# A change to a kernel

A Trainium2 kernel in raw Bass. Each change is traced through the code before it is run; then its result is given, and at the end why.

## The inputs

From the reference program:

~~~python
D_MODEL = 2048
BATCH = 1
SEQ = 256
DEPTH = 2
DEC_BATCH = 8
DEC_SEQ = 1
PAST_LEN = 2048
PAGE_SIZE = 128
N_A_LAYERS = DEPTH // 2
N_B_LAYERS = DEPTH - N_A_LAYERS
DN_HEAD_DIM = 128
DN_QK_HEADS = D_MODEL // 128
DN_V_HEADS = 2 * DN_QK_HEADS
DN_KEY_DIM = DN_QK_HEADS * DN_HEAD_DIM
DN_VAL_DIM = DN_V_HEADS * DN_HEAD_DIM
DN_CONV_DIM = 2 * DN_KEY_DIM + DN_VAL_DIM
DN_CONV_W = 4
DN_CHUNK = 64
DN_IN_DIM = DN_CONV_DIM + DN_VAL_DIM + 2 * DN_V_HEADS
SWA_HEAD_DIM = 64
SWA_HEADS = D_MODEL // SWA_HEAD_DIM
SWA_KV_HEADS = SWA_HEADS // 8
SWA_GROUP = SWA_HEADS // SWA_KV_HEADS
SWA_Q_DIM = SWA_HEADS * SWA_HEAD_DIM
SWA_KV_DIM = SWA_KV_HEADS * SWA_HEAD_DIM
WINDOW = 128
ATTN_SCALE = SWA_HEAD_DIM ** -0.5
REL_BUCKETS = 32
REL_MAX_DIST = 128
D_FF = -(-8 * D_MODEL // (3 * 256)) * 256
EPS = 1e-6
kernel_name = 'yoco_gated_deltanet_swa_sink_step'
_drawn_inputs = setup_inputs
def setup_inputs(seed: int = 0) -> dict:
    key = jax.random.key(seed)
    ks = jax.random.split(key, 24)
    def nrm(k, shape, scale):
        return jax.random.normal(k, shape, jnp.float32) * scale
    D = D_MODEL
    dt = jnp.exp(jax.random.uniform(ks[11], (N_A_LAYERS, DN_V_HEADS), jnp.float32,
                                    minval=math.log(1e-3), maxval=math.log(1e-1)))
    return {
        'x_prompt': nrm(ks[0], (BATCH, SEQ, D), 1.0),
        'x_sample': nrm(ks[1], (DEC_BATCH, DEC_SEQ, D), 1.0),
        'state_delta': nrm(ks[2], (N_A_LAYERS, DEC_BATCH, DN_V_HEADS, DN_HEAD_DIM, DN_HEAD_DIM), 0.05),
        'state_conv': nrm(ks[3], (N_A_LAYERS, DEC_BATCH, DN_CONV_W - 1, DN_CONV_DIM), 1.0),
        'cache_k_win': nrm(ks[4], (DEC_BATCH, WINDOW, SWA_KV_HEADS, SWA_HEAD_DIM), 1.0),
        'cache_v_win': nrm(ks[5], (DEC_BATCH, WINDOW, SWA_KV_HEADS, SWA_HEAD_DIM), 1.0),
        'norm_mix': 1.0 + nrm(ks[6], (DEPTH, D), 0.05),
        'norm_ffn': 1.0 + nrm(ks[7], (DEPTH, D), 0.05),
        'w_in_a': nrm(ks[8], (N_A_LAYERS, D, DN_IN_DIM), D ** -0.5),
        'conv_w_a': nrm(ks[9], (N_A_LAYERS, DN_CONV_W, DN_CONV_DIM), DN_CONV_W ** -0.5),
        'a_log': jnp.log(jax.random.uniform(ks[10], (N_A_LAYERS, DN_V_HEADS), jnp.float32, minval=1.0, maxval=16.0)),
        'dt_bias': dt + jnp.log(-jnp.expm1(-dt)),
        'gnorm_a': 1.0 + nrm(ks[12], (N_A_LAYERS, DN_HEAD_DIM), 0.05),
        'w_out_a': nrm(ks[13], (N_A_LAYERS, DN_VAL_DIM, D), DN_VAL_DIM ** -0.5),
        'norm_kv': 1.0 + nrm(ks[14], (D,), 0.05),
        'w_kv': nrm(ks[15], (D, 2 * SWA_KV_DIM), D ** -0.5),
        'w_q_b': nrm(ks[16], (N_B_LAYERS, D, SWA_Q_DIM), D ** -0.5),
        'w_o_b': nrm(ks[17], (N_B_LAYERS, SWA_Q_DIM, D), SWA_Q_DIM ** -0.5),
        'sinks': nrm(ks[18], (N_B_LAYERS, SWA_HEADS), 0.5),
        'rel_bias': nrm(ks[19], (REL_BUCKETS, SWA_HEADS), 0.5),
        'w_gate_up': nrm(ks[20], (DEPTH, D, 2 * D_FF), D ** -0.5),
        'w_down': nrm(ks[21], (DEPTH, D_FF, D), D_FF ** -0.5),
        'norm_final': 1.0 + nrm(ks[22], (D,), 0.05),
    }
def setup_inputs(seed=0):
    import zlib
    import numpy as np
    out = dict(_drawn_inputs(seed))
    spreads = {}
    factors = {'sinks': 6.522}
    for name, (base, spread) in spreads.items():
        noise = np.random.default_rng([zlib.crc32(name.encode()), seed]).standard_normal(out[name].shape)
        drawn = base * np.exp(spread * noise) if base else spread * noise
        out[name] = __import__('jax').numpy.asarray(drawn.astype(out[name].dtype))
    for name, factor in factors.items():
        out[name] = (out[name] * factor).astype(out[name].dtype)
    return out
~~~

## The kernel

This version passes the check below. Parts that the changes do not touch are left out, as marked.

~~~python
from contextlib import ExitStack
import concourse.bass as bass
import numpy as np
from concourse import mybir
ALU = mybir.AluOpType
ACT = mybir.ActivationFunctionType
AX = mybir.AxisListType
F32 = mybir.dt.float32
F32R = mybir.dt.float32r
ds = bass.ds
P = 128
HP = P // 2
# ... lines 13 to 22 left out
SEL = 8
NSEL = 2 * SEL + 8
def shape_constants():
# ... lines 26 to 28 left out
    same = lambda m: row // m == col // m
# ... lines 30 to 44 left out
    part, r = np.where(y < SEL, y // 2, -1), y % 2
    token = row // 32 + 4 * r == np.arange(SEL)[None, :]
    first = [np.where(r == k, (part == 0) * 1.0 - (part == 1) + (part == 2), 0.0) for k in range(2)]
    rest = [1.0 * ((r == k) & (part == 1)) for k in range(2)]
    c = np.concatenate([c, token & (part == 0), token & (part == 3), *first, *rest,
                        1.0 * ((part == 0) | (part == 1)) - (part == 2), part == 2, part == 3, part != 3
                        ], axis=1).astype(np.float32)
    return np.ascontiguousarray(c), np.ascontiguousarray(np.concatenate([onehot, floor], axis=1))
def yoco_step(nc, x_prompt, x_sample, state_delta, state_conv, cache_k, cache_v, norm_mix, norm_ffn,
# ... lines 54 to 57 left out
    NP = x_prompt.shape[1]
    NB = x_sample.shape[0]
    T = NP + NB
# ... lines 61 to 67 left out
    KV = cache_k.shape[2]
    HD = cache_k.shape[3]
    NBLK = NP // P
    QS = float(P) ** -0.5
    ATT = float(HD) ** -0.5
    assert NB == SEL and NP == 2 * CHUNK and VH == 32 and T * 4 <= 2048
# ... lines 74 to 97 left out
    gc_dram = nc.dram_tensor("gc_spread", [VH, NP], F32, kind="Internal").ap()
# ... lines 99 to 101 left out
    with ctx:
# ... lines 103 to 108 left out
        bank = lower + [upper[:, i, :] for i in range(4)]
# ... lines 110 to 130 left out
        norm_h = sb("norm_h", [P, 2, T])
        dl = ExitStack()
        with dl:
# ... lines 134 to 142 left out
            gc_rows = sd("gc_rows", [VH, NP])
            setup = ExitStack()
            with setup:
# ... lines 146 to 164 left out
                x_rows = su("x_rows", [P, NBLK, D])
            tail = ExitStack()
            with tail:
# ... lines 168 to 180 left out
                gcb = st_("gcb", [P, 2, NP])
# ... lines 182 to 194 left out
                vn = st_("vn", [P, 2, P])
                vn2 = st_("vn2", [P, 2, P])
                S1 = st_("S1", [P, 2, P])
                S2 = st_("S2", [P, 2, P])
                s_dec = st_("s_dec", [P, 2, NB, P])
                strow = st_("strow", [4 * (3 + NB), P])
                crow = st_("crow", [P, 4, 3 + NB])
                kmask = st_("kmask", [P, 2, P], F32R)
                dec_dr = st_("dec_dr", [P, 2, P], F32R)
                kq_diag = st_("kq_diag", [P, 2 * (P + 1)])
                q_sq = st_("q_sq", [P, T])
                ones_r = st_("ones_r", [P, P], F32R)
                floor = st_("floor", [P, P])
                k_hl = st_("k_hl", [P, 2, T], F32R)
                kv_pad = st_("kv_pad", [P, 3, P])
                dec_qk = st_("dec_qk", [P, NB])
                dec_sel = st_("dec_sel", [P, 2, NB])
                sc_g = st_("sc_g", [P, 4])
                sc_b = st_("sc_b", [P, 4])
                sc_n = st_("sc_n", [P, 2])
                sc_e = st_("sc_e", [P, 4])
                sc_eg = st_("sc_eg", [P, 2, NB])
                sc_eb = st_("sc_eb", [P, 2, 3])
                sqn, oT, rhs, UF, Fm = norm_sq, norm_h, vn, NT, Xm
                vv = cacc[:, 2:4, :]
                dec_k = Pa[:, 0:2, :].rearrange("p a n -> p (a n)")
                dec_d = Pb[:, :, :].rearrange("p (h a) n -> p h (a n)", h=2)
        low = ExitStack()
        with low:
            a_hi = sb("a_hi", [P, FT, T], F32R, low)
            a_lo = sb("a_lo", [P, FT, T], F32R, low)
            x_res = sb("x_res", [P, KT, T], F32, low)
            f_pair = sb("f_pair", [P, 4, T], F32, low)
            f_gate, f_h = f_pair[:, 0:2, :], f_pair[:, 2:4, :]
            f_sq = sb("f_sq", [P, 4, T], F32, low)
            part = sb("part", [P, 4, T], F32, low)
            k_t = sb("k_t", [P, NB, 2, P], F32, low)
            scores_sb = sb("scores", [P, 2, 2, 3 * WINDOW], F32, low)
        att = ExitStack()
        with att:
            def sa(name, shape, dt=F32):
                return sb(name, shape, dt, att)
            ao_hi = sa("ao_hi", [P, KT, T], F32R)
# ... lines 238 to 245 stand in the diff
            k_win = sa("k_win", [P, NB, KV, HD])
            v_win = sa("v_win", [P, NB, KV, HD])
            smx = sa("smx", [P, 2, 2, 2])
            snm = sa("snm", [P, 2, 2, 2])
            ssum = sa("ssum", [P, 2, 2, 2])
            ses = sa("ses", [P, 2, 2, 2])
            srec = sa("srec", [P, 2, 2, 2])
            bias_d = sa("bias_d", [P, KV, WINDOW])
            sink_d = sa("sink_d", [P, KV])
            q_dec = sa("q_dec", [P, NB, QP])
            sdc = sa("sdc", [P, 2, WINDOW])
            dstat = sa("dstat", [P, 5, 2])
            pdT = sa("pdT", [P, NB, 4, 2])
# ... lines 259 to 264 stand in the diff
        with fin:
            y_tok = sb("y_tok", [P, NBLK, D], F32, fin)
            y_dec = sb("y_dec", [P, P], F32, fin)
            y_root = sb("y_root", [P, 2 + NB], F32, fin)
            y_gd = sb("y_gd", [P, NB, KT], F32, fin)
        w_landed = [sem(f"w_landed{i}") for i in range(RAW)]
        hi_ready = sem("hi_ready")
        lo_ready = sem("lo_ready")
        w_used = sem("w_used")
        masks_in_s = sem("masks_landed")
        ident_in = sem("ident_landed")
        gains_in = sem("gains_landed")
        taps_in = sem("taps_landed")
        prev_in = sem("conv_state_landed")
        x_in = [sem(f"x_landed{i}") for i in range(5)]
        x_turned = sem("x_turned")
        x_copied = sem("x_copied")
        x_squared = sem("x_squared")
        x_half = sem("x_half")
        x_part = sem("x_part")
        aux_turned = sem("aux_turned")
        aux_copied = sem("aux_copied")
        prev_turned = sem("conv_state_turned")
        prev_copied = sem("conv_state_copied")
        prev_dve = sem("prev_dve")
        consts_set = sem("consts_set")
        pads_set = sem("pads_set")
        ba_pe = sem("ba_pe")
        ba_act = sem("ba_act")
        ba_dve = sem("ba_dve")
        tables_done = sem("tables_done")
        norm_added = sem("norm_added")
        norm_ln = sem("norm_ln")
        norm_rstd = sem("norm_rstd")
        norm_scaled = sem("norm_scaled")
        norm_hi = sem("norm_hi")
        norm_lo = sem("norm_lo")
        unit_squared = sem("unit_squared")
        part_half = sem("part_half")
        part_ready = sem("part_ready")
        unit_hi = sem("unit_hi")
        unit_lo = sem("unit_lo")
        gate_scaled = sem("gate_scaled")
        f_mult = sem("f_mult")
# ... lines 309 to 381 left out
        k_out = sem("k_out")
# ... lines 383 to 387 left out
        key_last = sem("key_last")
# ... lines 389 to 441 left out
        def tiles(pe, c, tl, part=None, cut=6, ends=None, own=False):
# ... lines 443 to 455 left out
            if part in (None, 0):
                pe.wait_ge(hi_ready, 4 * q + (s + 1))
            for t, bk, xh, xl, first, last in tl if part is None or own else tl[:cut] if part == 0 else tl[cut:]:
                nc.tensor.matmul(bank[bk][:, 0:T], high(t), xh, start=first, stop=False)
                nc.tensor.matmul(bank[bk][:, 0:T], high(t), xl, start=False, stop=False)
            if own or part != 0:
# ... lines 462 to 464 left out
            if part != 0:
# ... lines 466 to 510 left out
        def first_scale(dve, j):
            after(dve, norm_lo, j - 1)
            for t in (2 * j, 2 * j + 1):
                m = nc.vector.scalar_tensor_tensor((norm_h, norm_sq)[j % 2][:, t % 2, :], x_first[:, t, :],
                                                   gains[:, t:t + 1], rstd[:, :], ALU.mult, ALU.mult)
            m.then_inc(norm_scaled, 1)
        def first_hi(act, j):
            act.wait_ge(norm_scaled, j + 1)
            nc.scalar.activation(h_hi[:, 2 * j:2 * j + 2, :], (norm_h, norm_sq)[j % 2][:, :, :], ACT.Copy
                                 ).then_inc(norm_hi, 1)
        def first_lo(dve, j):
            dve.wait_ge(norm_hi, j + 1)
            nc.vector.tensor_tensor(h_lo[:, 2 * j:2 * j + 2, :], (norm_h, norm_sq)[j % 2][:, :, :],
# ... lines 524 to 528 left out
        def part_unit(dve, k, n):
            dve.wait_ge(unit_squared, n + (4 * k + 1))
            nc.vector.tensor_tensor(f_sq[:, 0:2, :], f_sq[:, 0:2, :], f_sq[:, 2:4, :], ALU.add).then_inc(part_half, 1)
            if n == 0 or k == 3:
                dve.wait_ge(part_half, 7 * k + n + 1)
                nc.vector.tensor_tensor(part[:, n:n + 1, :], f_sq[:, 0:1, :], f_sq[:, 1:2, :], ALU.add
                                        ).then_inc(part_ready, 1)
            else:
# ... lines 537 to 539 left out
                nc.vector.tensor_tensor(part[:, 0:1, :], part[:, 0:1, :], f_sq[:, 0:1, :], ALU.add).then_inc(part_ready, 1)
        def norm_pe(pe, which, bk):
# ... lines 542 to 544 left out
            nc.tensor.matmul(bank[bk][:, 0:T], ones, part[:, 0, :], start=True, stop=True).then_inc(norm_added, 1)
# ... lines 546 to 556 left out
            for t in range(4 * n, 4 * n + 4):
                m = nc.scalar.activation(gained(which)[0][:, t, :], x_res[:, t, :], ACT.Copy, scale=gains[:, g + t:g + t + 1])
            m.then_inc(unit_hi, 1)
        def lo_unit(dve, which, n):
            g = GAIN[which] * KT
            hi, lo = gained(which)
            dve.wait_ge(unit_hi, split_count(which, n))
            for t in range(4 * n, 4 * n + 4):
                m = nc.vector.scalar_tensor_tensor(lo[:, t, :], x_res[:, t, :], gains[:, g + t:g + t + 1],
                                                   hi[:, t, :].bitcast(F32), ALU.mult, ALU.subtract)
            m.then_inc(unit_lo, 1)
        BEFORE = ["ffn0", "mix1", "ffn1", "final"]
        def unit_act(act, k, n, slot):
            last = k == 1 and n == 3
            if slot == 0 and k < 3:
                hi_unit(act, "kv" if last else BEFORE[k], n)
            elif slot == 1:
                square_unit(act, k, n)
            elif slot == 2 and k == 3:
                act.wait_ge(unit_squared, 12 + n + 1)
                for t in range(4 * n, 4 * n + 4):
                    m = nc.scalar.activation(x_res[:, t, :], x_res[:, t, :], ACT.Copy, scale=gains[:, 5 * KT + t:5 * KT + t + 1])
                m.then_inc(unit_hi, 1)
            elif slot == 2 and last:
                hi_unit(act, "mix1", 3)
        def unit_dve(dve, k, n, slot):
            last = k == 1 and n == 3
            if slot == 1 and k < 3:
                lo_unit(dve, "kv" if last else BEFORE[k], n)
            elif slot == 2:
                part_unit(dve, k, n)
            elif slot == 3 and last:
                lo_unit(dve, "mix1", 3)
        def pool_after_delta(pool):
            pool.wait_ge(head_done, GROUPS)
            pool.wait_ge(s_stored, 32 * GROUPS)
            pool.wait_ge(prompt_state_stored, 16 * GROUPS)
            pool.wait_ge(st_stored, 128 * GROUPS)
            pool.wait_ge(x_spilled, 16)
            for u in range(4):
                if u:
                    pool.wait_ge(x_back, 16 * u)
                    pool.wait_ge(w_used, C_OUT + UNIT["out"] * u + 4)
                tiles_u = slice(4 * u * T, 4 * (u + 1) * T)
# ... lines 601 to 606 stand in the diff
            pool.wait_ge(vwin_in, 32)
            pool.dma_start(v_win[WINDOW - 1:WINDOW, :, :, :], newtok[:, 1, :].rearrange("b (k d) -> b k d", k=KV)
                           ).then_inc(vrow_in, 16)
            for o_, dst in enumerate((kwin_s, vwin_s)):
                pool.dma_start(dst[:, WINDOW - 1, :, :].rearrange("b k d -> b (k d)"), newtok[:, o_, :]
                               ).then_inc(stored, 16)
            pool.dma_start(kwin_p[0].rearrange("w k d -> w (k d)"), ktw[:, :]).then_inc(stored, 16)
            pool.dma_start(vwin_p[0], vtk[:, 1, :, :]).then_inc(stored, 16)
        def act_after_delta(act):
            def columns(base, per, k, last=False, done=0):
                for j in range(done, 4 * per):
                    u, slot = divmod(j, per)
                    if not (last and j == 4 * per - 1):
                        split_hi(act, chunk(base, RAW, 0, j + 1))
                    if k in (1, 3) and j == 0:
                        silu(k // 2, FT // 2 - 1)
                    elif k in (1, 3) and j == 2:
                        hidden_hi(k // 2, FT // 2 - 1)
                    if u:
                        unit_act(act, k, u - 1, slot)
                    if k == 3 and u == 0 and slot == 3:
                        nc.scalar.preload_act_table_set("natural_log_exp_and_others")
                    if k == 1 and u == 3 and 17 <= slot < 20:
                        hi_unit(act, "kv", slot - 17)
            def silu(l, n):
                act.wait_ge(gate_scaled, n + (FT // 2 * l + 1))
                nc.scalar.activation(f_gate[:, :, :], f_gate[:, :, :], ACT.Silu).then_inc(f_silued, 1)
            def hidden_hi(l, n):
                act.wait_ge(f_mult, n + (FT // 2 * l + 1))
                nc.scalar.activation(a_hi[:, ds(2 * n, 2), :], f_h[:, :, :], ACT.Copy).then_inc(f_hi, 1)
            def ffn(l):
                per = UNIT["gu"]
                def once(i, first=False):
                    for j in range(2 * per):
                        split_hi(act, chunk(C_GU[l], 2 * per, i, j + 1))
                        if first and j < 3:
                            unit_act(act, 2 * l, 3, j)
                        elif first and j == 5:
                            norm_act(act, f"ffn{l}", 4)
                        elif j == 0:
                            silu(l, 2 * i - 1)
                        elif j == 2:
                            hidden_hi(l, 2 * i - 1)
                        elif j == per:
                            silu(l, 2 * i)
                        elif j == per + 2:
                            hidden_hi(l, 2 * i)
                once(0, True)
                with act.Fori(1, FT // 4) as i:
                    once(i)
                columns(C_DOWN[l], UNIT["down"], 2 * l + 1, last=l == 1)
            columns(C_OUT, UNIT["out"], 0, done=14)
            ffn(0)
            for j in range(UNIT["kv"]):
                split_hi(act, chunk(C_KV, RAW, 0, j + 1))
                unit_act(act, 1, 3, j)
                if j == 5:
                    norm_act(act, "kv", 4)
                    act.wait_ge(norm_rstd, 3)
                    nc.scalar.activation(rs_dec[:, :, :], bc(rstd[:, NP:T], 2, QP), ACT.Copy).then_inc(rows_spread, 1)
            def columns_out():
                act.wait_ge(cols_turned, 1)
                nc.scalar.activation(rs_col[:, 0:2], bank[5][:, 0:2 * P:P], ACT.Copy, scale=ATT).then_inc(cols_out, 1)
# ... lines 670 to 679 stand in the diff
                if n == 0:
                    m = nc.scalar.activation(newtok, bank[4][0:NB, :].rearrange("p (j n) -> p j n", j=2), ACT.Copy)
                elif n == 1:
                    m = nc.scalar.activation(ktw[:, :], bank[5][:, 0:2 * P], ACT.Copy)
                elif n == 2:
                    m = nc.scalar.activation(vtk[:, 1, :, :], halves(bank[5][:, 2 * P:4 * P]), ACT.Copy)
                elif n == 3:
                    m = nc.scalar.activation(vtk[:, 0, :, :], halves(bank[0][:, 0:2 * P]), ACT.Copy)
                else:
                    b = 2 * (n - 4)
                    src = bank[(1, 4, 5, 0)[n - 4]][:, :].rearrange("p (b r n) -> p b r n", b=2, r=2)
                    m = nc.scalar.activation(k_t[:, b:b + 2, :, 0:WINDOW - 1], src[:, :, :, 0:WINDOW - 1], ACT.Copy)
                m.then_inc(t_copied, 1)
            def query_out(i):
                act.wait_ge(w_used, C_Q + 4 * (i + 1))
                for n in range(2):
                    m = nc.scalar.activation(qT[:, 2 * i + n, :], bank[(2 * (i % 2) if i else 6) + n][:, 0:T], ACT.Copy)
                m.then_inc(u_read, 1)
            def decode_queries(kv):
                act.wait_ge(u_read, U_Q + 2 * kv + 2)
                after(act, d_s, kv)
                e = HD * (kv % 2)
                for h in range(2):
                    nc.scalar.activation(q_dec[e:e + HD, :, h:8:2].rearrange("p b t -> p t b"),
                                         qT[HD * h:HD * (h + 1), 4 * kv:4 * kv + 4, NP:T], ACT.Copy).then_inc(d_q, 1)
            def exponentials(g, p):
                act.wait_ge(p_max, 7 * g + 6)
                for k in range(2):
                    for h in range(2):
                        s = score(2 * g + p)[:, h, 0:256] if k == 0 else score(2 * g + p)[:, h, 256:384]
                        nc.scalar.activation(s, s, ACT.Exp, bias=snm[:, p, k, h:h + 1],
                                             accum_out=ssum[:, p, k, h:h + 1]).then_inc(p_exp, 1)
                if p == 0:
                    act.wait_ge(p_max, 7 * g + 7)
                    nc.scalar.activation(ses[:, :, :, :], ses[:, :, :, :], ACT.Exp).then_inc(p_exp, 1)
            def turned_out(n):
                act.wait_ge(p_turn, n + 1)
                after(act, p_o, n)
                nc.scalar.activation(pT[:, 0:4, :], bank[6][:, :], ACT.Copy).then_inc(p_copy, 1)
                nc.scalar.activation(pT[:, 4:6, :], bank[7][:, 0:2 * P], ACT.Copy).then_inc(p_copy, 1)
            def heads_hi(n):
                act.wait_ge(p_o, n + 1)
                nc.scalar.activation(ao_hi[:, n, 0:NP], bank[7][:, 2 * P:4 * P], ACT.Copy).then_inc(p_hi, 1)
            def decode_exp(kv):
                act.wait_ge(d_soft, 6 * kv + 5)
                for k in range(2):
                    nc.scalar.activation(sdc[:, k, :], sdc[:, k, :], ACT.Exp, bias=dstat[:, 1, k:k + 1],
                                         accum_out=dstat[:, 3, k:k + 1]).then_inc(d_exp, 1)
                act.wait_ge(d_soft, 6 * kv + 6)
                nc.scalar.activation(dstat[:, 2, :], dstat[:, 2, :], ACT.Exp).then_inc(d_exp, 1)
            def decode_probs_out(kv):
                act.wait_ge(d_back, kv + 1)
                after(act, d_o, kv)
                nc.scalar.activation(pdT[:, :, :, :].rearrange("p b t h -> p b (t h)"),
                                     bank[4][:, 0:2 * P].rearrange("p (b n) -> p b n", b=NB)[:, :, 0:8], ACT.Copy
                                     ).then_inc(d_pT, 1)
            def decode_hi(kv):
                act.wait_ge(d_o, kv + 1)
                nc.scalar.activation(ao_hi[:, 4 * kv:4 * kv + 4, NP:T], bank[5][:, 0:4 * NB], ACT.Copy).then_inc(d_hi, 1)
            for i in range(10):
                kv, odd = (i - 2) // 2, i % 2
                for j in range(4):
                    if j == 0 and 1 <= i <= 8:
                        query_out(i - 1)
                    split_hi(act, chunk(C_Q, RAW, 0, 4 * i + j + 1))
                    if i == 0:
                        if j == 0:
                            columns_out()
                            kv_out()
                        for n in ((), (0, 1, 2, 3), (4, 5), (6, 7))[j]:
                            tokens_out(n)
                        continue
                    if j == 0:
                        if i >= 2 and not odd:
                            decode_queries(kv)
                        elif i >= 3:
                            decode_exp(kv)
                        if i >= 2:
                            turned_out(2 * (i - 2))
                    elif j == 1:
                        if i == 9:
                            heads_hi(2 * (i - 2))
                            decode_probs_out(kv)
                            decode_hi(kv)
                            turned_out(2 * (i - 2) + 1)
                        elif i >= 2:
                            heads_hi(2 * (i - 2))
                    elif j == 2:
                        if i == 9:
                            heads_hi(2 * (i - 2) + 1)
                            continue
                        if i >= 2:
                            turned_out(2 * (i - 2) + 1)
                        exponentials(i - 1, 0)
                        if i >= 3 and odd:
                            decode_probs_out(kv)
                    elif i < 9:
                        if odd and i >= 3:
                            decode_hi(kv)
                        if i >= 2:
                            heads_hi(2 * (i - 2) + 1)
                        exponentials(i - 1, 1)
            columns(C_O, UNIT["o"], 2, done=8)
            act.wait_ge(stored, 16 * 5)
            ffn(1)
            act.wait_ge(part_ready, 15)
            for n in range(4):
                act.wait_ge(u_read, U_DOWN[1] + 4 + n)
                nc.scalar.activation(f_sq[:, n, :], x_res[:, KT - 4 + n, :], ACT.Square).then_inc(unit_squared, 1)
            for c in range(3):
                act.wait_ge(norm_added, 5 + c)
                n = 1 if c < 2 else NB
                nc.scalar.activation(y_root[:, c:c + n], bank[c][:, 0:n], ACT.Ln, bias=bias_c[:, 0:1], scale=1.0 / D
                                     ).then_inc(norm_ln, 1)
# ... lines 794 to 796 left out
            for i in range(0, KT // 2, 2):
                act.wait_ge(y_turned, i + 1 + (i > 5))
                for b in range(NBLK):
# ... lines 800 to 809 left out
        def pe_after_delta(pe):
# ... lines 811 to 847 left out
                        ends=y_part if l == 1 else None)
            columns(C_OUT, UNIT["out"], U_OUT, o_hi, o_lo, at_end=(head_done, GROUPS), done=12)
            ffn(0)
            for j in range(UNIT["kv"]):
                if j == 0:
                    pe.wait_ge(u_read, U_KV - 1)
                elif j == 5:
                    norm_pe(pe, "kv", 4)
                if j % 2 == 0:
                    pe.wait_ge(unit_lo, split_count("kv", j // 2))
                tiles(pe, chunk(C_KV, RAW, 0, j),
                      [(4 * kk + n, n, ao_hi[:, 2 * j + kk, :], ao_lo[:, 2 * j + kk, :], 2 * j + kk == 0,
                        2 * j + kk == KT - 1) for kk in range(2) for n in range(4)])
            def tokens(h):
                if h == 0:
                    pe.wait_ge(rows_spread, 1)
                    for b in range(2):
                        nc.tensor.transpose(bank[5][:, b * P:(b + 1) * P], rstd[:, b * P:(b + 1) * P], ident)
                    for k in range(2):
                        m = nc.tensor.transpose(bank[5][:, (2 + k) * P:(3 + k) * P], rs_dec[:, 4 * k:4 * k + 4, :], ident)
                    m.then_inc(cols_turned, 1)
                elif h == 2:
                    pe.wait_ge(u_read, U_Q)
                    for j in range(4):
                        m = nc.tensor.transpose(bank[4][0:NB, j * P:(j + 1) * P], kvT[:, j, NP:T], ident)
                elif h == 3:
                    pe.wait_ge(cols_out, 2)
                    for j in range(4):
                        m = nc.tensor.transpose(bank[5][:, j * P:(j + 1) * P], kvT[:, j, P:2 * P], ident)
                    m.then_inc(t_turned, 1)
                    for j in range(2):
                        m = nc.tensor.transpose(bank[0][:, j * P:(j + 1) * P], kvT[:, 2 + j, 0:P], ident)
                elif h >= 4:
                    b = 2 * (h - 4)
                    if h == 4:
                        pe.wait_ge(kwin_in, 32)
                    else:
                        pe.wait_ge(t_copied, (0, 1, 3, 4)[h - 4])
                    w = WINDOW - 1
                    for n in range(4):
                        m = nc.tensor.transpose(bank[(1, 4, 5, 0)[h - 4]][:, n * P:n * P + w],
                                                k_win[0:w, b + n // 2, 2 * (n % 2):2 * (n % 2) + 2, :], ident[0:w, 0:w])
                if h >= 2:
# ... lines 891 to 910 stand in the diff
                pe.wait_ge(p_norm, 2 * n + 2)
                after(pe, p_copy, 2 * n)
                for h in range(2):
                    for kb in range(2):
                        nc.tensor.transpose(bank[6][:, (2 * h + kb) * P:(2 * h + kb + 1) * P],
                                            score(n)[:, h, kb * P:(kb + 1) * P], ident)
                after(pe, p_lo, n)
                for h in range(2):
                    m = nc.tensor.transpose(bank[7][:, h * P:(h + 1) * P], score(n)[:, h, 2 * P:3 * P], ident)
                m.then_inc(p_turn, 1)
# ... lines 921 to 934 stand in the diff
                pe.wait_ge(d_q, 2 * kv + 2)
                pe.wait_ge(key_last, 2)
                r = slice(HD * (kv % 2), HD * (kv % 2 + 1))
                for k in range(2):
                    for c in range(4):
                        b = 4 * k + c
                        m = nc.tensor.matmul(bank[4][QP * c:QP * (c + 1), k * P:(k + 1) * P], q_dec[r, b, :],
                                             k_t[r, b, kv // 2, :], start=True, stop=True,
                                             tile_position=(HD * (kv % 2), QP * c))
                m.then_inc(d_s, 1)
            def decode_back(kv):
                pe.wait_ge(p_add, min(16 * kv + 24, 64))
                pe.wait_ge(d_norm, 3 * kv + 3)
                for k in range(2):
                    m = nc.tensor.transpose(bank[4][:, k * P:(k + 1) * P], sdc[:, k, :], ident)
                m.then_inc(d_back, 1)
            def decode_values(kv):
                pe.wait_ge(d_pT, kv + 1)
                pe.wait_ge(vwin_in, 32)
                pe.wait_ge(vrow_in, 16)
                out = bank[5][:, 0:4 * NB].rearrange("p (t b) -> p t b", b=NB)
                for b in range(NB):
                    for h in range(2):
                        m = nc.tensor.matmul(out[HD * h:HD * (h + 1), :, b], v_win[:, b, kv, :], pdT[:, b, :, h],
                                             start=True, stop=True)
                m.then_inc(d_o, 1)
            def attention(i, h):
                kv, odd, n = (i - 2) // 2, i % 2, 2 * (i - 2)
                if i == 0:
                    tokens(h)
                elif i == 9:
                    if h == 0:
                        turn_probs(n)
                    elif h == 1:
                        values(n)
                    elif h == 2:
                        decode_back(kv)
                    elif h == 3:
                        decode_values(kv)
                        turn_probs(n + 1)
                    elif h == 4:
                        values(n + 1)
                elif h == 0 and i >= 2:
                    turn_probs(n)
                elif h == 1:
                    scores(n + 2)
                elif h == 2 and i >= 2:
                    values(n)
# ... lines 983 to 1024 left out
            def turn_pair(i):
                for b in range(NBLK):
# ... lines 1027 to 1030 left out
            def token_sums(squares, first, last):
                for c in range(3):
# ... lines 1033 to 1035 left out
                    else:
                        m = nc.tensor.matmul(bank[c][:, 0:NB], ones, squares[:, NP:T], start=first, stop=last)
# ... lines 1038 to 1041 left out
            token_sums(part[:, 0, :], True, False)
# ... lines 1043 to 1077 left out
        def decay_rows_in(eng, G):
            after(eng, et_exp, 3 * G)
            eng.wait_ge(masks_in_s, 16)
            eng.dma_start(gcb[:, :, :], gc_dram[ds(2 * G, 2), :].unsqueeze(0).broadcast_to([P, 2, NP])
# ... lines 1082 to 1088 left out
        def _(sp):
# ... lines 1090 to 1095 left out
            for j in range(4):
                if j < 2:
                    load(sp, first_chunk(j), w_in_v[:, 4 * j:4 * j + 4, ds(0, P)], w_in_v[:, 4 * j:4 * j + 4, ds(D, P)])
                elif j == 2:
# ... lines 1100 to 1103 left out
                    load(sp, first_ba(0), *rows2(w_in_v, 0, 8, slice(w_in_n - P, w_in_n)))
# ... lines 1105 to 1113 left out
            def group_weights(g, first=False, second=False, cached=False):
                for j in range(2 if first else 0, 12):
# ... lines 1116 to 1120 left out
                    if first and j == 3:
                        load(sp, first_ba(1), *rows2(w_in_v, 8, 8, slice(w_in_n - P, w_in_n)))
# ... lines 1123 to 1157 left out
            def small_attention_loads():
# ... lines 1159 to 1161 left out
                for k in range(KV):
# ... lines 1163 to 1165 left out
                    sp.dma_start(sink_d[:, k:k + 1], each).then_inc(dec_bias_in, 16)
            for j in range(2 * UNIT["out"]):
                u, k = divmod(j, UNIT["out"])
                load(sp, chunk(C_OUT, RAW, 0, j), *rows2(w_out_v, 2 * k, 2, slice(u * 512, u * 512 + 512)))
# ... lines 1170 to 1179 left out
            for j in range(2 * UNIT["out"], 4 * UNIT["out"]):
                u, k = divmod(j, UNIT["out"])
                load(sp, chunk(C_OUT, RAW, 0, j), *rows2(w_out_v, 2 * k, 2, slice(u * 512, u * 512 + 512)))
            ffn_weights(0)
            for j in range(UNIT["kv"]):
                load(sp, chunk(C_KV, RAW, 0, j), *rows2(w_kv_v, 2 * j, 2, slice(0, 512)))
# ... lines 1186 to 1196 left out
            for i in range(8):
                for j in range(4):
                    load(sp, chunk(C_Q, RAW, 0, 4 * i + j), *rows2(w_q_v, 4 * j, 4, slice(256 * i, 256 * (i + 1))))
# ... lines 1200 to 1216 left out
        def _(pool):
# ... lines 1218 to 1230 left out
            def cached_rows(g):
                after(pool, silu_done, 2 * g)
                after(pool, dec_padded, 5 * g)
                pool.tensor_copy(cacc[:, :, NP:T], prevconv[:, ds(g, 1), :, :]).then_inc(pool_prev, 1)
# ... lines 1235 to 1248 left out
            def first_inverse(G):
                pool.wait_ge(inv_dve, 15 * G + 1)
                pool.tensor_tensor(Um[:, 0:2, :], bc(ident_h, 1, 2), PaT[:, 0:2, :], ALU.subtract).then_inc(um_ready, 1)
                for b in range(2):
                    at, to = slice(HP * b, HP * (b + 1)), slice(HP * (1 - b), HP * (2 - b))
# ... lines 1254 to 1257 left out
            def decode_pads(G):
# ... lines 1259 to 1264 left out
                k, q = qk[:, 1, NP:T], qk[:, 0, NP:T]
# ... lines 1266 to 1270 left out
                for h in range(2):
                    pool.tensor_copy(thrice(1 + h), three(vv[:, h, NP:T])).then_inc(dec_padded, 1)
            def first_turn():
# ... lines 1274 to 1278 left out
                pool.dma_start(gcb[:, :, :], gc_dram[0:2, :].unsqueeze(0).broadcast_to([P, 2, NP])).then_inc(gc_first, 16)
# ... lines 1280 to 1307 left out
        def _(act):
# ... lines 1309 to 1320 left out
            nc.scalar.activation(x_first[:, :, NP:T].rearrange("p t b -> p b t"),
                                 bank[6][:, 0:P].rearrange("p (b t) -> p b t", b=NB), ACT.Copy).then_inc(x_copied, 1)
            for t in range(KT):
                act.wait_ge(x_turned, t + 2)
                nc.scalar.activation(x_first[:, t, 0:NP], bank[t % 4][:, 0:NP], ACT.Copy).then_inc(x_copied, 1)
# ... lines 1326 to 1360 left out
            def write_gates(n):
# ... lines 1362 to 1375 left out
                elif n == 3:
                    act.wait_ge(ba_pe, 3)
                    nc.scalar.activation(gc_rows[:, :], bank[5][0:VH, 0:NP], ACT.Copy).then_inc(ba_act, 1)
# ... lines 1379 to 1389 left out
            def unit_copy(g, u, odd):
# ... lines 1391 to 1407 left out
                nc.scalar.activation(crow[:, 2 * u:2 * u + 2, :], craw[:, 2 * u:2 * u + 2, NP:NP + 3 + NB], ACT.Copy)
# ... lines 1409 to 1413 left out
                for t in (2 * u, 2 * u + 1):
                    nc.scalar.activation(cacc[:, t, 0:NP], craw[:, t, 0:NP], ACT.Copy,
# ... lines 1416 to 1430 left out
            def decode_out(G):
                act.wait_ge(dec_pe, 3 * G + 3)
                nc.scalar.activation(oT[:, :, NP:T], B[1][:, 0:2 * NB].rearrange("p (h b) -> p h b", h=2),
# ... lines 1434 to 1457 left out
            def step(G, n):
# ... lines 1459 to 1478 left out
                elif n == 7:
                    act.wait_ge(inv_pe, 12 * G + 6)
                    nc.scalar.activation(twos(Um), pair23, ACT.Copy).then_inc(inv_act, 1)
                    for b in range(2):
                        at, to = slice(HP * b, HP * (b + 1)), slice(HP * (1 - b), HP * (2 - b))
                        m = nc.scalar.activation(Us[to, :, :], pair23[at, 1, :].rearrange("p (m n) -> p m n", m=2), ACT.Copy)
                    m.then_inc(inv_act, 1)
                elif n == 11:
                    act.wait_ge(inv_pe, 12 * G + 9)
                    for b in range(2):
                        at = slice(HP * b, HP * (b + 1))
# ... lines 1490 to 1511 left out
                elif n == 19:
# ... lines 1513 to 1516 left out
                    nc.scalar.activation(oT[:, :, 0:NP], B[2][:, :].rearrange("p (h n) -> p h n", h=2),
# ... lines 1518 to 1607 left out
        def _(pe):
            pe.wait_ge(ident_in, 32)
            nc.tensor.transpose(bank[6][:, 0:P], x_rows_d[:, :], ident).then_inc(x_turned, 1)
            for t in range(KT):
# ... lines 1612 to 1614 left out
                for b in range(NBLK):
# ... lines 1616 to 1666 left out
            def block(b):
                return slice(HP * b, HP * (b + 1))
            def quarter(b, half_):
                at = HP * b + QP * half_
                return slice(at, at + QP)
# ... lines 1672 to 1683 left out
            def step(G, n):
# ... lines 1685 to 1774 left out
                elif n == 15:
# ... lines 1776 to 1783 left out
                    nc.tensor.matmul(B[0][:, 3 * P:3 * P + NB], kv_pad[:, 0, :], qk[:, 0, NP:T], start=True,
                                     stop=True).then_inc(dec_pe, 1)
                elif n == 16:
                    pe.wait_ge(seq_dve, 7 * G + 1)
                    for h in range(2):
                        m = nc.tensor.matmul(B[2][:, h * NP:h * NP + P], vn[:, h, :], intraT[:, 2 * h, :],
# ... lines 1790 to 1814 left out
                elif n == 19:
                    pe.wait_ge(seq_dve, 7 * G + 5)
                    pe.wait_ge(qdec_ready, G + 1)
                    for h in range(2):
                        out = B[2][:, h * NP + P:(h + 1) * NP]
# ... lines 1820 to 1830 left out
                elif n == 21:
# ... lines 1832 to 1835 left out
                    for r in range(2):
                        for c in range(4):
                            at = slice(32 * c, 32 * c + 32)
# ... lines 1839 to 1920 left out
        def _(dve):
# ... lines 1922 to 1935 left out
            for t, sel in enumerate((slice(0, KT), slice(KT, 2 * KT), slice(2 * KT, CT, 2), slice(2 * KT + 1, CT, 2))):
# ... lines 1937 to 1962 left out
            def write_gates(n):
# ... lines 1964 to 1974 left out
                elif n == 1:
# ... lines 1976 to 1981 left out
                    tt(dexp[:, :, :], bc(ba[:, 6, NP:T], 1, VH), eye, ALU.mult).then_inc(ba_dve, 1)
                    dve.wait_ge(consts_set, 3)
                    for q_, src in ((0, 6), (1, 1)):
                        nc.vector.tensor_copy(gb_pad[:, q_, :].rearrange("p (c y) -> p c y", c=4)[:, :, 0:NB].rearrange(
                            "p c (k r) -> p c k r", r=2), ba[:, src, NP:T].rearrange("p (r c) -> p c r", r=2).unsqueeze(
# ... lines 1987 to 1993 left out
            def conv(g, u, k):
# ... lines 1995 to 2001 left out
                n = T if j == 3 else NP
# ... lines 2003 to 2241 left out
            def add_columns(base, per, k, last=False, done=0):
                for j in range(done, 4 * per):
# ... lines 2244 to 2256 left out
                    if k == 3 and u == 3 and slot in (4, 6):
                        dve.wait_ge(*((part_ready, 15) if slot == 4 else (part_half, 25)))
                        tt(part[:, 0, :], part[:, 0, :], part[:, slot // 2 - 1, :], ALU.add).then_inc(part_half, 1)
# ... lines 2260 to 2266 left out
            f_up = norm_h
# ... lines 2268 to 2321 left out
            def keys_values_out():
                dve.wait_ge(norm_rstd, 3)
                dve.wait_ge(w_used, C_Q)
                for n in range(4):
                    m = tt(kvT[:, n, :], bank[n][:, 0:T], rstd[:, :], ALU.mult)
# ... lines 2327 to 2329 left out
            def maxima(n):
# ... lines 2331 to 2337 left out
                for h in range(2):
                    s, b = bank[4 + h], bias[:, g % 2, 2 * p + h, :]
                    stt(score(n)[:, h, 0:256], s[:, 0:256], rs_col[:, 1:2], b, ALU.mult, ALU.add).then_inc(p_add, 1)
                    stt(score(n)[:, h, 256:384], s[:, 256:384], rs_col[:, 0:1], b[:, 128:256], ALU.mult, ALU.add
# ... lines 2342 to 2365 left out
            def heads_lo(n):
                dve.wait_ge(p_hi, n + 1)
                tt(ao_lo[:, n, 0:NP], bank[7][:, 2 * P:4 * P], ao_hi[:, n, 0:NP].bitcast(F32), ALU.subtract
                   ).then_inc(p_lo, 1)
            def decode_soft(kv):
                dve.wait_ge(d_s, kv + 1)
                dve.wait_ge(dec_bias_in, 16 * 2 * KV)
                after(dve, d_back, kv)
                for k in range(2):
                    stt(sdc[:, k, :], bank[4][:, k * P:(k + 1) * P], rs_col[:, 2 + k:3 + k], bias_d[:, kv, :], ALU.mult, ALU.add
                        ).then_inc(d_soft, 1)
                dve.wait_ge(d_soft, 6 * kv + 2)
                nc.vector.tensor_reduce(dstat[:, 0, :], sdc[:, :, :], AX.X, ALU.max).then_inc(d_soft, 1)
                sk = sink_d[:, kv:kv + 1].broadcast_to([P, 2])
                dve.wait_ge(d_soft, 6 * kv + 3)
                tt(dstat[:, 0, :], dstat[:, 0, :], sk, ALU.max).then_inc(d_soft, 1)
                dve.wait_ge(d_soft, 6 * kv + 4)
                ts(dstat[:, 1, :], dstat[:, 0, :], -1.0, None, ALU.mult).then_inc(d_soft, 1)
                dve.wait_ge(d_soft, 6 * kv + 5)
                tt(dstat[:, 2, :], dstat[:, 1, :], sk, ALU.add).then_inc(d_soft, 1)
            def decode_normalise(kv):
                dve.wait_ge(d_exp, 3 * kv + 3)
                tt(dstat[:, 4, :], dstat[:, 3, :], dstat[:, 2, :], ALU.add).then_inc(d_norm, 1)
                dve.wait_ge(d_norm, 3 * kv + 1)
                nc.vector.reciprocal(dstat[:, 4, :], dstat[:, 4, :]).then_inc(d_norm, 1)
                dve.wait_ge(d_norm, 3 * kv + 2)
                tt(sdc[:, :, :], sdc[:, :, :], bc(dstat[:, 4, :], 2, WINDOW), ALU.mult).then_inc(d_norm, 1)
            def decode_lo(kv):
                dve.wait_ge(d_hi, kv + 1)
                tt(ao_lo[:, 4 * kv:4 * kv + 4, NP:T], bank[5][:, 0:4 * NB].rearrange("p (t b) -> p t b", b=NB),
                   ao_hi[:, 4 * kv:4 * kv + 4, NP:T].bitcast(F32), ALU.subtract).then_inc(d_lo, 1)
# ... lines 2397 to 2451 left out
            tt(y_gd[:, :, :], x_res[:, :, NP:T].rearrange("p t b -> p b t"), bc(y_root[:, 2:2 + NB], 2, KT), ALU.mult
               ).then_inc(unit_lo, 1)
            for i in range(1, KT // 2, 2):
                dve.wait_ge(y_turned, i + 1 + (i > 5))
                for b in range(NBLK):
# ... lines 2457 to 2483 left out
~~~

## The check

Each version is built for the chip and then run in the instruction-level simulator with its race detector on. The run must end, and the outputs must be finite and agree with the reference within bounds. A version can fail by a data race, a semaphore race, a deadlock, NaN or inf, wrong values, a read of memory that it has not written, or a refusal by the build. The simulator fills memory that was never written with NaN and refuses most reads of bytes that still belong to an earlier tile. The race detector takes semaphore waits and drains, with what follows from them, as order. Queue order serves between TensorE's matmuls and transposes, except in the row-tile case below; on another engine it does not order a compute instruction's write after an earlier compute instruction's read, whatever the distance. It also counts as data races, when nothing orders them, two engines on one PSUM bank and 32-partition quadrant, reads included; two matmuls from different row tiles of one tiling mode into one bank and quadrant; and two Pool instructions in which different Q7 cores both read or both write the same 16 partitions, the cores being counted from each operand's start partition. A wait on an engine's compute instruction covers its earlier compute instructions. Most reads of SBUF or PSUM bytes last written under another tensor's name are refused, padding included.

## Change 1, to the kernel above

~~~diff
--- before.py
+++ after.py
@@ -238,8 +238,9 @@
             ao_lo = sa("ao_lo", [P, KT, T], F32R)
             qT = sa("qT", [P, KT, T])
             kvT = sa("kvT", [P, 4, T])
-            kswap = sa("kswap", [P, 2, NP])
-            vtk = sa("vtk", [P, NBLK, KV, HD])
+            v_gap = sa("v_gap", [P, NBLK, 2 * KV + 1, HD])
+            vtk = v_gap[:, :, 1:2 * KV:2, :]
+            k_odd = sa("k_odd", [P, 2, NP])
             ktw = sa("ktw", [P, KV * HD])
             sink_all = sa("sink_all", [P, HEADS])
             bias = sa("bias", [P, 2, 4, 2 * WINDOW])
@@ -259,6 +260,9 @@
             rs_dec = sa("rs_dec", [P, NB, QP])
             rs_col = sa("rs_col", [P, 4])
             pT = f_sq[:, :, :].rearrange("p a n -> p (a n)")[:, 0:6 * WINDOW].rearrange("p (a n) -> p a n", a=6)
+            wide = lambda t, n: t[:, :, :].rearrange("p a n -> p (a n)")[:, 0:n * NP].rearrange("p (k n) -> p k n", k=n)
+            k_upper = wide(part, KV)
+            k_lower = [wide(norm_h, 2), k_odd[:, :, :]]
             newtok = norm_sq[0:NB, :, :].rearrange("p a n -> p (a n)")[:, 0:2 * KV * HD].rearrange(
                 "p (a n) -> p a n", a=2)
         fin = ExitStack()
@@ -601,6 +605,10 @@
                 pool.dma_start(x_res[:, :, :].rearrange("p t n -> p (t n)")[:, tiles_u], x_spill[:, tiles_u]
                                ).then_inc(x_back, 16)
             pool.wait_ge(k_out, 2)
+            pool.memset(k_upper[HD:P, :, :], 0.0)
+            for k in k_lower:
+                pool.memset(k[0:HD, :, :], 0.0)
+            pool.memset(v_gap[:, :, 0:2 * KV + 1:2, :], 0.0)
             pool.memset(q_dec[:, :, 8:QP], 0.0).then_inc(key_last, 1)
             pool.wait_ge(t_copied, 8)
             pool.tensor_copy(k_t[:, :, :, WINDOW - 1].rearrange("p b r -> p r b"), kvT[:, 0:2, NP:T]).then_inc(key_last, 1)
@@ -670,10 +678,11 @@
                 nc.scalar.activation(rs_col[:, 2:4], bank[5][:, 2 * P:4 * P:P], ACT.Copy, scale=ATT).then_inc(cols_out, 1)
             def kv_out():
                 act.wait_ge(k_out, 2)
-                for n in range(2):
-                    for h in range(2):
-                        nc.scalar.activation(kswap[HD * h:HD * (h + 1), n, :],
-                                             kvT[HD * (1 - h):HD * (2 - h), n, 0:NP], ACT.Copy)
+                for e in range(2):
+                    nc.scalar.activation(k_upper[0:HD, e:KV:2, :], kvT[HD * e:HD * (e + 1), 0:2, 0:NP], ACT.Copy)
+                for t in range(2):
+                    for e in range(2):
+                        nc.scalar.activation(k_lower[t][HD:P, e, :], kvT[HD * e:HD * (e + 1), t, 0:NP], ACT.Copy)
             def tokens_out(n):
                 act.wait_ge(t_turned, {0: 1, 1: 2, 2: 2, 3: 3}.get(n, n))
                 halves = lambda ap: ap.rearrange("p (k d) -> p k d", k=KV)
@@ -891,20 +900,19 @@
                     m.then_inc(t_turned, 1)
             def scores(n):
                 g, p = divmod(n, 2)
-                kv, t = g // 2, g // 4
+                kv = g // 2
                 if n == 0:
                     pe.wait_ge(t_copied, 8)
+                    pe.wait_ge(key_last, 1)
                 pe.wait_ge(u_read, U_Q + g + 1)
                 after(pe, p_add, 4 * n)
                 after(pe, d_soft, 6 * (g // 2) - 4)
                 after(pe, d_pT, (g - 1) // 2)
                 after(pe, d_lo, (g - 1) // 2)
                 for h in range(2):
-                    r = slice(HD * h, HD * (h + 1))
-                    k = kvT[r, t, 0:NP] if h == kv % 2 else kswap[r, t, :]
-                    s = bank[4 + h]
-                    nc.tensor.matmul(s[:, 0:2 * P], qT[r, n, P:2 * P], k, start=True, stop=True)
-                    m = nc.tensor.matmul(s[:, 2 * P:3 * P], qT[r, n, 0:P], k[:, 0:P], start=True, stop=True)
+                    k, s = k_lower[kv // 2][:, kv % 2, :] if h else k_upper[:, kv, :], bank[4 + h]
+                    nc.tensor.matmul(s[:, 0:2 * P], qT[:, n, P:2 * P], k, start=True, stop=True)
+                    m = nc.tensor.matmul(s[:, 2 * P:3 * P], qT[:, n, 0:P], k[:, 0:P], start=True, stop=True)
                 m.then_inc(p_s, 1)
             def turn_probs(n):
                 g, p = divmod(n, 2)
@@ -921,14 +929,14 @@
             def values(n):
                 kv = n // 4
                 pe.wait_ge(p_copy, 2 * n + 2)
-                r = [slice(HD * h, HD * (h + 1)) for h in range(2)]
+                v = [[v_gap[:, kb, 2 * kv + 1 - h:2 * kv + 3 - h, :] for h in range(2)] for kb in range(2)]
                 for kb in range(2):
                     for h in range(2):
-                        nc.tensor.matmul(bank[7][r[h], 3 * P:4 * P], vtk[:, kb, kv, :], pT[:, 2 * h + kb, :],
-                                         start=(kb == 0), stop=(kb == 1))
+                        nc.tensor.matmul(bank[7][:, 3 * P:4 * P], v[kb][h], pT[:, 2 * h + kb, :],
+                                         start=(kb == 0 and h == 0), stop=(kb == 1 and h == 1))
                 for h in range(2):
-                    m = nc.tensor.matmul(bank[7][r[h], 2 * P:3 * P], vtk[:, 0, kv, :], pT[:, 4 + h, :], start=True,
-                                         stop=True)
+                    m = nc.tensor.matmul(bank[7][:, 2 * P:3 * P], v[0][h], pT[:, 4 + h, :], start=(h == 0),
+                                         stop=(h == 1))
                 m.then_inc(p_o, 1)
             def decode_scores(kv):
                 pe.wait_ge(p_add, 16 * kv + 16)
~~~

### Trace

1. The diff, hunk by hunk.
- Hunk 1: `kswap` goes. New SBUF tensors are `v_gap` [128, 2, 9, 64] and `k_odd` [128, 2, 256]; `vtk` becomes the odd slots 1, 3, 5, 7 of `v_gap`.
- Hunk 2: `k_upper` is a [128, 4, 256] view of `part`; `k_lower` is a [128, 2, 256] view of `norm_h` plus `k_odd`.
- Hunk 3: four Pool memsets after `pool.wait_ge(k_out, 2)`, none with an increment.
- Hunk 4: `kv_out` copies keys into `k_upper[0:64]` and `k_lower[t][64:128]`.
- Hunk 5: `scores` waits on `key_last >= 1` at n = 0 and contracts over 128 partitions into banks 4 and 5.
- Hunk 6: `values` uses 128-column stationaries from `v_gap` and accumulates both h in bank 7.

2. Shapes and space. KV = 4, HD = 64, NP = 256, T = 264. `part` flattens to 1056 columns and the view needs 1024; `norm_h` flattens to 528 and needs 512. `k_odd` replaces `kswap` byte for byte. `v_gap` takes 2·9·64·4 = 4608 bytes against 2048 for the old `vtk`, a growth of 2560 bytes. The total cannot be formed from the printed allocations.

3. Key layout. Head kv sits in `kvT[64*(kv%2):…, kv//2]`, by the removed line. `k_upper[0:HD, e:KV:2]` with e = 0 gives slots 0 and 2 from rows 0:64 of tiles 0 and 1; e = 1 gives slots 1 and 3 from rows 64:128. So slot kv holds head kv. `k_lower[t][HD:P, e]` holds head 2t+e, and `scores` reads `k_lower[kv // 2][:, kv % 2]`. For n = 0, 7, 15: kv = 0, 1, 3. With h = 0 query rows 64:128 meet zeros, with h = 1 rows 0:64 do. `qT[:, n, :]` is written on all partitions by `query_out`, waited for by `u_read >= U_Q + g + 1`, so the zeros multiply finite values.

4. Value layout. For kv = 0: h = 0 takes slots 1:3 = [V0, 0], h = 1 takes 0:2 = [0, V0]. For kv = 3: 7:9 = [V3, 0] and 6:8 = [0, V3]; slot 8 is the last of 9. The two slots are contiguous, 128 fp32 stationary columns. `kwin_p`/`vwin_p` stores: `vtk[:, 1, :, :]` is now runs of 64 elements, last dim contiguous, after `t_copied >= 8`.

5. Written bits in bank 7. The Trainium skill, PSUM — Partial Sum Buffer, states that a first matmul clears the bits of the whole bank on the quadrants written, and leaves data. Group one (columns 384:512) starts at kb = 0, h = 0 on all four quadrants and adds three more matmuls. Group two (columns 256:384) starts after group one has stopped; its start clears bits only, and h = 1 then accumulates on columns just set. No group is open across another's start. All matmuls use the full 128 rows, so there is one row tile.

6. Are the zeros and copies ordered before TensorE reads? The four memsets precede the `q_dec` memset that makes `key_last` 1, and a wait on a compute instruction covers that engine's earlier compute instructions; `pe.wait_ge(key_last, 1)` closes it. The next increment follows on the same queue, so value 1 has one source. `kv_out` runs at i = 0, j = 0, before every `tokens_out`, and `pe.wait_ge(t_copied, 8)` covers it. `values(0)` comes at i = 2, after `scores(0)` at i = 1 in TensorE's queue, behind the same waits. No cycle arises: Pool's path to `key_last` 1 needs only `k_out >= 2`, which precedes `scores`. ScalarE and Pool write disjoint partitions of the key views and disjoint slots of `v_gap`.

7. Neighbours on Pool. The check counts cores from each operand's start partition and calls it a race when different cores write the same 16 partitions in two Pool instructions. The printed sequence after `k_out >= 2`:
- `k_upper[64:128]`: start 64, so cores 0–3 write partitions 64–127.
- `k_lower[0][0:64]`, `k_lower[1][0:64]`: cores 0–3 write partitions 0–63, disjoint from the first.
- `v_gap[:, …]`: start 0, cores 4–7 write partitions 64–127.
- `q_dec[:, …]`: the same, cores 4–7 on 64–127.

Is anything between the first memset and the fourth? No `wait_ge` and no drain stands there, and the first memset carries no increment. The Trainium skill, GPSIMD Engine Reference, warns that consecutive Pool instructions are no barrier between the cores: each starts the next instruction once its own share is finished. Partitions 64–79 are thus written by core 0 (`k_upper`) and by core 4 (`v_gap`) with nothing ordering them. The rule is worded by partitions, as the PSUM rule is by bank and quadrant, so distinct bytes do not lift it. This is a data race, present on every schedule.

8. Write after read on `part`. Its last reader before the memset is `norm_pe(pe, "kv", 4)`, which increments `norm_added`. `keys_values_out` waits on `norm_rstd >= 3` and `w_used >= C_Q`, which follow that matmul. The lines that increment `k_out` are left out; in the passing code `k_out >= 2` already guards reads of `kvT`, written after those waits on VectorE, so VectorE's earlier `part_unit` accesses are covered as well. The next writer is `part_unit(dve, 2, n)`, behind `unit_squared`, issued by ScalarE in `columns(C_O, …)` after its `p_o` waits, which cover all score matmuls.

9. Write after read on `norm_h`, alias `f_up`. The lines of its FFN use are left out. `k_out` comes from VectorE after layer 0's FFN, and `act.wait_ge(f_mult, …)` shows the product is counted. Reuse in `ffn(1)` follows the output projection, which depends on attention results. Both views keep their tensor's own name.

10. Fresh names. `k_odd[0:64]` is written by the memset and `k_odd[64:128]` by `kv_out`, both e. All nine slots of `v_gap` are written for both blocks: even ones by the memset, odd ones by `tokens_out(2)` and `(3)`. No read reaches unwritten bytes. Allocation addresses shift by 2560 bytes after `v_gap`; the allocator lines are left out.

11. Removed lines carried no waits. The cross-half ScalarE copies are fp32 SBUF to SBUF, starting at partitions 0 or 64, element aligned. `heads_hi` and `heads_lo` still wait on `p_o` and `p_hi` for bank 7.

12. Weighing. The arithmetic, PSUM flags, first writes and cross-engine waits all close. Space is an unformed sum with small growth. The one open fault is step 7: the memset starting at partition 64 followed, without a wait, by full-width memsets on Pool. It is met at the start of the attention phase, before any score is computed. The forecast is a data race; the version would pass only if the detector applied the core rule to overlapping bytes alone.

Verdict before the run: it fails with a data race (chance of passing: 30 in 100).

### Result

The version failed with a data race.

~~~text
RaceCondition: Serialization hazard (Pool instruction with Q7 core 0 writing SBUF partitions 64-79 then Pool instruction with Q7 core 4 writing SBUF partitions 64-79): the earlier instruction is Pool instruction #263 and engine Pool is only synchronized with Pool instructions through #258 when the current instruction issues; two Q7 cores both reading, or both writing, the same 16 SBUF partitions at the same time can corrupt data and hang the Pool engine (seen on trn2 hardware). Make the Pool engine wait for the earlier instruction's completion before it issues the current one.
Earlier instruction:
I-3512 :  PL Memset wait:S[k_out]>=2 out=[dt.float32@part_set+67584:[[1056, 64], [1, 1024]]] mode=Const constant=0 
Current instruction:
I-3515 :  PL Memset out=[dt.float32@v_gap_set:[[1152, 128], [576, 2], [128, 5], [1, 64]]] mode=Const constant=0 
~~~

## Trying a fix

Step 7 found this: #263 is the `k_upper` memset from partition 64 (core 0 on 64-79), the current one the `v_gap` memset (core 4 there). Pool writes after the first need matching cores or a wait, `q_dec` and the `k_t` copy included; splitting keeps `key_last` counts.

~~~diff
--- before.py
+++ after.py
@@ -609,6 +609,9 @@
             for k in k_lower:
                 pool.memset(k[0:HD, :, :], 0.0)
-            pool.memset(v_gap[:, :, 0:2 * KV + 1:2, :], 0.0)
-            pool.memset(q_dec[:, :, 8:QP], 0.0).then_inc(key_last, 1)
+            for h in range(2):
+                pool.memset(v_gap[HD * h:HD * (h + 1), :, 0:2 * KV + 1:2, :], 0.0)
+                m = pool.memset(q_dec[HD * h:HD * (h + 1), :, 8:QP], 0.0)
+            m.then_inc(key_last, 1)
+            pool.wait_ge(key_last, 1)
             pool.wait_ge(t_copied, 8)
             pool.tensor_copy(k_t[:, :, :, WINDOW - 1].rearrange("p b r -> p r b"), kvT[:, 0:2, NP:T]).then_inc(key_last, 1)
~~~

Every memset now covers one half, so cores 0-3 always serve partitions 0-63 from start 0 and 64-127 from start 64. The full-width `k_t` copy follows `key_last` 1, which covers all of them; increment 2 stays last, and Pool's new wait needs only its own memset, so no cycle arises. No space is added. The remaining risk is a hidden fault in the reuse of `part` or `norm_h`, whose later writers are partly left out. Chance of passing: 82 in 100.

The patched version read memory that it had not written, or went out of bounds.

~~~text
RuntimeError: Attempt to read data for sbuf tensor x_res (id: 93) accessed memory that's potentially conflicting with
  - rs_col (line 104, 
~~~

### A second try, on top of the first

The first fault is gone; it hid the space that step 2 left unformed. The message, cut after `rs_col (line 104,`, has bytes of `x_res` overlapping `rs_col`. Likely `att` starts where `low` did: `a_hi` and `a_lo` take 2·44·264·4 = 92928 bytes, then `x_res` follows. The `att` tensors sum to 92904; with `sink_d`, `dstat` and `rs_col` likely padded to 32 bytes, 92960, so `rs_col` lies at 92928. The 2560 bytes added by `v_gap` did it. A repair within `att` must save at least 32 bytes, padding included. The blocks can share the zero slot between them: 17 slots instead of 18 save 256 bytes. Placing `v_gap` last, with the 2048-byte `bias_d` in its slot, leaves `bias`, `k_win` and `v_win` at the passing kernel's addresses.

~~~diff
--- before.py
+++ after.py
@@ -239,6 +239,5 @@
             qT = sa("qT", [P, KT, T])
             kvT = sa("kvT", [P, 4, T])
-            v_gap = sa("v_gap", [P, NBLK, 2 * KV + 1, HD])
-            vtk = v_gap[:, :, 1:2 * KV:2, :]
+            bias_d = sa("bias_d", [P, KV, WINDOW])
             k_odd = sa("k_odd", [P, 2, NP])
             ktw = sa("ktw", [P, KV * HD])
@@ -252,5 +251,4 @@
             ses = sa("ses", [P, 2, 2, 2])
             srec = sa("srec", [P, 2, 2, 2])
-            bias_d = sa("bias_d", [P, KV, WINDOW])
             sink_d = sa("sink_d", [P, KV])
             q_dec = sa("q_dec", [P, NB, QP])
@@ -260,4 +258,6 @@
             rs_dec = sa("rs_dec", [P, NB, QP])
             rs_col = sa("rs_col", [P, 4])
+            v_gap = sa("v_gap", [P, 2 * NBLK * KV + 1, HD])
+            vtk = v_gap[:, 1:2 * NBLK * KV:2, :].rearrange("p (b k) d -> p b k d", k=KV)
             pT = f_sq[:, :, :].rearrange("p a n -> p (a n)")[:, 0:6 * WINDOW].rearrange("p (a n) -> p a n", a=6)
             wide = lambda t, n: t[:, :, :].rearrange("p a n -> p (a n)")[:, 0:n * NP].rearrange("p (k n) -> p k n", k=n)
@@ -610,5 +610,5 @@
                 pool.memset(k[0:HD, :, :], 0.0)
             for h in range(2):
-                pool.memset(v_gap[HD * h:HD * (h + 1), :, 0:2 * KV + 1:2, :], 0.0)
+                pool.memset(v_gap[HD * h:HD * (h + 1), 0:2 * NBLK * KV + 1:2, :], 0.0)
                 m = pool.memset(q_dec[HD * h:HD * (h + 1), :, 8:QP], 0.0)
             m.then_inc(key_last, 1)
@@ -933,5 +933,5 @@
                 kv = n // 4
                 pe.wait_ge(p_copy, 2 * n + 2)
-                v = [[v_gap[:, kb, 2 * kv + 1 - h:2 * kv + 3 - h, :] for h in range(2)] for kb in range(2)]
+                v = [[v_gap[:, 2 * (KV * kb + kv) + 1 - h:2 * (KV * kb + kv) + 3 - h, :] for h in range(2)] for kb in range(2)]
                 for kb in range(2):
                     for h in range(2):
~~~

The sum falls to 92704 bytes with padding, 224 below `x_res`. Slots 0, 2, up to 16 hold zeros and the odd ones values; the last pair is 15:17, and block 1 head 0 with h = 1 takes 8:10, a zero slot then its values. The risks are a different padding or base than assumed, and `bias_d` and `sink_d` loading at lower addresses behind left-out waits. Both seem smaller than the gain. Chance of passing: 80 in 100.

The patched version passed the check.

The last result confirms that the halved memsets, with Pool's wait before the `k_t` copy, satisfy the core rule and that the shorter layout no longer puts `rs_col` on `x_res`; the patched version was not run on a chip. It cures both faults, and the change's full-width contractions stay. No run tested that wait, the shared slot or the `bias_d` move alone. The common base and the padding remain guesses at left-out allocator lines.

## Why change 1 failed

Two rules decide the case. By the check's description and the first message, two Pool instructions race when nothing orders them and different Q7 cores write the same 16 partitions, with cores counted from each operand's start partition; bytes need not overlap. Before the change this stretch held only the `q_dec` memset and the full-width `k_t` copy. Both start at partition 0, so each partition group kept one core.

The second rule is the check's refusal of a read of bytes that another tensor holds. A tensor that grows moves those placed after it in its stack, so none of them may come to lie on bytes that another tensor still uses. The old `vtk` was small enough for that, and `v_gap` was not.

The first message reports corruption and a hang seen on trn2.

The trace in hindsight. Step 7 decided the first result. It cited the GPSIMD page for the missing barrier and took its core numbers from the check. That result settles step 12's doubt: the rule applies across different tensors.

Step 2 is wrong that the total cannot be formed from the printed allocations, and step 12 passed over it as small growth. Step 12 is also wrong that step 7 was the one open fault, and that the version would pass if the core rule went by overlapping bytes: the space fault would still have failed it. The printed `sa` lines, with `a_hi` and `a_lo`, were enough for a close estimate, and the run after the first try showed that the total mattered. Step 10 noted the address shift but rested on left-out allocator lines, and steps 8 and 9 rested on the left-out `k_out` increments. The patched version writes the `part` and `norm_h` views behind the same `k_out` wait, and the simulator finds no fault there; a chip was not run.

To carry over. When a change adds a Pool instruction whose operand starts above partition 0, count cores from each operand's start partition for the Pool instructions around it. Where two different cores both read or both write one 16-partition group, look for a wait on the earlier instruction's completion between them, even if the tensors differ. When a tensor grows, add up its stack against the nearest tensor still in use, padding included, however small the growth.
